# A change to a kernel

A Trainium2 kernel in raw Bass. Each change is traced through the code before it is run; then its result is given, and at the end why.

## The inputs

From the reference program:

~~~python
D_MODEL = 2048
BATCH = 1
SEQ = 256
DEPTH = 1
A_HEADS = 16
A_HEAD_DIM = 128
IDX_HEADS = 16
IDX_DIM = 64
INDEX_TOPK_MAX = 256
B_HEADS = 16
Q_LORA = 512
KV_LORA = 512
QK_NOPE = 128
QK_ROPE = 64
V_HEAD = 128
ROPE_THETA = 10000.0
D_FF = 5632
CONV_W = 3
PLE_DIM = 256
N_BRANCH = 2
Q_BLOCK = 128
DEEPNORM_ALPHA = (2.0 * DEPTH) ** 0.25
DEEPNORM_BETA = (8.0 * DEPTH) ** -0.25
LN_EPS = 1e-5
RMS_EPS = 1e-6
NEG = -1e30
SPLITS = (
    A_HEADS * A_HEAD_DIM,
    A_HEAD_DIM,
    A_HEAD_DIM,
    IDX_HEADS * IDX_DIM,
    IDX_DIM,
    IDX_HEADS,
    Q_LORA,
    KV_LORA,
    QK_ROPE,
    N_BRANCH * D_MODEL,
)
D_IN = sum(SPLITS)
kernel_name = "hybrid_dsa_mla_convffn_deepnorm_block"
_drawn_inputs = setup_inputs
def setup_inputs(seed: int = 0) -> dict:
    key = jax.random.key(seed)
    ks = jax.random.split(key, 24)
    f32 = jnp.float32
    nrm = lambda k, shape, fan_in, gain=1.0: jax.random.normal(k, shape, f32) * (gain * fan_in ** -0.5)
    L = DEPTH
    return {
        'x': jax.random.normal(ks[0], (BATCH, SEQ, D_MODEL), f32),
        'p': jax.random.normal(ks[1], (DEPTH, BATCH, SEQ, PLE_DIM), f32),
        'w_in': nrm(ks[2], (L, D_MODEL, D_IN), D_MODEL),
        'q_a_norm': 1.0 + 0.02 * jax.random.normal(ks[3], (L, Q_LORA), f32),
        'kv_a_norm': 1.0 + 0.02 * jax.random.normal(ks[4], (L, KV_LORA), f32),
        'w_uq': nrm(ks[5], (L, Q_LORA, B_HEADS, QK_NOPE + QK_ROPE), Q_LORA),
        'w_uk': nrm(ks[6], (L, KV_LORA, B_HEADS, QK_NOPE), KV_LORA),
        'w_uv': nrm(ks[7], (L, KV_LORA, B_HEADS, V_HEAD), KV_LORA),
        'w_branch_a': nrm(ks[8], (L, A_HEADS * A_HEAD_DIM, D_MODEL), A_HEADS * A_HEAD_DIM),
        'w_branch_b': nrm(ks[9], (L, B_HEADS * V_HEAD, D_MODEL), B_HEADS * V_HEAD),
        'w_o': nrm(ks[10], (L, D_MODEL, D_MODEL), D_MODEL, DEEPNORM_BETA),
        'ln1_g': 1.0 + 0.02 * jax.random.normal(ks[11], (L, D_MODEL), f32),
        'ln1_b': 0.02 * jax.random.normal(ks[12], (L, D_MODEL), f32),
        'w_up': nrm(ks[13], (L, D_MODEL, 2 * D_FF), D_MODEL),
        'conv_w': nrm(ks[14], (L, CONV_W, 2 * D_FF), CONV_W),
        'conv_b': 0.02 * jax.random.normal(ks[15], (L, 2 * D_FF), f32),
        'w_down': nrm(ks[16], (L, D_FF, D_MODEL), D_FF, DEEPNORM_BETA),
        'w_pg': nrm(ks[17], (L, D_MODEL, D_MODEL), D_MODEL),
        'b_pg': 0.02 * jax.random.normal(ks[18], (L, D_MODEL), f32),
        'w_pe': nrm(ks[19], (L, PLE_DIM, D_MODEL), PLE_DIM),
        'ln2_g': 1.0 + 0.02 * jax.random.normal(ks[20], (L, D_MODEL), f32),
        'ln2_b': 0.02 * jax.random.normal(ks[21], (L, D_MODEL), f32),
    }
def setup_inputs(seed=0):
    import zlib
    import numpy as np
    out = dict(_drawn_inputs(seed))
    spreads = {}
    factors = {'q_a_norm': 8.0,
     'kv_a_norm': 8.0,
     'ln1_g': 3.007,
     'ln1_b': 2.985,
     'conv_b': 7.559,
     'b_pg': 64.0,
     'ln2_g': 8.28,
     'ln2_b': 7.958}
    for name, (base, spread) in spreads.items():
        noise = np.random.default_rng([zlib.crc32(name.encode()), seed]).standard_normal(out[name].shape)
        drawn = base * np.exp(spread * noise) if base else spread * noise
        out[name] = __import__('jax').numpy.asarray(drawn.astype(out[name].dtype))
    for name, factor in factors.items():
        out[name] = (out[name] * factor).astype(out[name].dtype)
    return out
~~~

## The kernel

This version passes the check below. Parts that the changes do not touch are left out, as marked.

~~~python
from contextlib import ExitStack
import numpy as np
import concourse.bass as bass
from concourse import mybir
F32 = mybir.dt.float32
F32R = mybir.dt.float32r
ALU = mybir.AluOpType
ACT = mybir.ActivationFunctionType
AX_X = mybir.AxisListType.X
P = 128
S = 256
D = 2048
HEADS = 16
HD = 128
ROPE = 64
LORA = 512
TOPK = 64
FF = 5632
PLE = 256
ALPHA = 2.0 ** 0.25
LN_EPS = 1e-5
RMS_EPS = 1e-6
NEG = -1e30
# ... lines 24 to 26 left out
AHEAD = 3
BLK = 8
UNIT = BLK * P
DT = D // P
FT = FF // P
LT = LORA // P
N_FEAT = 20
T_KIDX, T_WIDX, T_KA, T_VA, T_QIDX, T_CQ, T_CKV = 0, 1, 2, 3, 4, 12, 16
SC = P + S
BLOCKS = ((0, 0, P), (1, P, S))
U_FEAT, U_QA, U_UQ, U_UK, U_UV = 2 * N_FEAT, 2 * DT, 12, 8, 8
U_GATE, U_BRANCH, U_PLE, U_O, U_PG, U_UP = 4 * DT, 4 * DT, 4, 2 * DT, 2 * DT, 4 * FT
U_DOWN_TILE = -(-FT // BLK)
# ... lines 40 to 48 left out
C_BPG = C_LN2B + DT
C_QN = C_BPG + DT
# ... lines 51 to 57 stand in the diff
LN_DVE, LN_POOL = (0, 1), (2, 3)
class Count:
    def __init__(self, start=0):
        self.base, self.k = start, 0
    @property
    def value(self):
        return self.base + self.k
    def add(self, n=1):
        self.k += n
def repeat(eng, times, body, *counts):
    starts = [c.value for c, _ in counts]
    with eng.Fori(0, times) as i:
        for (c, n), s in zip(counts, starts):
            c.base, c.k = i * n + s, 0
        body(i)
        assert all(c.k == n for c, n in counts), [(c.k, n) for c, n in counts]
    for (c, n), s in zip(counts, starts):
        c.base, c.k = s + times * n, 0
def hybrid_block(nc, stream, x_t, p_t, params, consts_stay, consts_early, masks, out):
    with ExitStack() as ctx:
        def sb(name, shape, dt=F32):
            return ctx.enter_context(nc.sbuf_tensor(name, shape, dt))
        def overlay(*items):
            with ExitStack() as phase:
                return [phase.enter_context(nc.sbuf_tensor(n, s, d)) for n, s, d in items]
# ... lines 83 to 87 left out
        par = sb("par", [P, N_PAR])
        kc = sb("kc", [P, K_STAY])
# ... lines 90 to 96 stand in the diff
            ("rel", [P, 2, SC], F32), ("qi_st", [P, S], F32), ("top8", [P, 2, 8], F32),
            ("cnt", [P, 2], F32), ("spare", [P, 1], F32))
        _, bias, prob, prob_t, qa_st, qn_st, qp_st, v_st, nmx, sm, rsm = overlay(
# ... lines 100 to 108 stand in the diff
            ("x_hl", [P, DT, 2 * S], F32R), ("qa", [P, DT, S], F32),
            ("qk", [P, 40, S], F32), ("v_mla", [P, 2, D], F32),
# ... lines 111 to 113 left out
        qp, qn, kn = (qk[:, a:b] for a, b in ((0, 8), (8, 24), (24, 40)))
        _, x_raw = overlay(gap("g2", 88), ("x_raw", [P, DT, S], F32))
        _, c_sq, c_std = overlay(gap("g2b", 88), ("c_sq", [P, 2, LT, S], F32), ("c_std", [P, 2, S], F32))
# ... lines 117 to 119 left out
        res, _, ple = overlay(("res", [P, DT, S], F32), gap("g5", 95), ("ple", [P, DT, S], F32))
# ... lines 121 to 124 left out
        bank = [ctx.enter_context(nc.psum_tensor(f"bank{i}", [P, 2 * S], F32)) for i in range(8)]
        def sem(name):
            return ctx.enter_context(nc.semaphore(name))
# ... lines 128 to 130 left out
        mm_done = sem("mm_done")
        half_done = sem("half_done")
        bank_free = sem("bank_free")
        par_in, kc_in, ke_in, caus_in, dist_in, p_in, res_in = (sem(n) for n in (
            "par_in", "kc_in", "ke_in", "caus_in", "dist_in", "p_in", "res_in"))
        x_in = [sem(f"x_in{c}") for c in range(4)]
        x_hi, x_lo = sem("x_hi"), sem("x_lo")
        pre_mm, pre_read = sem("pre_mm"), sem("pre_read")
        qi_staged, idx_mm, relu_done, idx_used = (sem(n) for n in (
            "qi_staged", "idx_mm", "relu_done", "idx_used"))
        rms_sq, rms_mm, rms_std, rms_n, rms_hi, rms_lo = (sem(n) for n in (
            "rms_sq", "rms_mm", "rms_std", "rms_n", "rms_hi", "rms_lo"))
        rot_mm, rot_read, rot_mul, rot_done = (sem(n) for n in (
            "rot_mm", "rot_read", "rot_mul", "rot_done"))
        q_staged, v_staged, sc_a, sc_b, nmx_ready, exp_done, prob_ready = (sem(n) for n in (
            "q_staged", "v_staged", "sc_a", "sc_b", "nmx_ready", "exp_done", "prob_ready"))
        tr_mm, pt_a, pt_b, pv_mm, o_out, gate_th = (sem(n) for n in (
# ... lines 148 to 158 stand in the diff
        def chunk(c):
            return res[:, 4 * c:4 * c + 4]
        def over_tiles(v):
            return v[:].rearrange("p (o s) -> p o s", o=1).to_broadcast([P, 4, S])
        block = ctx.enter_context(nc.Block())
# ... lines 164 to 170 stand in the diff
            sp.dma_start(ke[:], consts_early).then_inc(ke_in, 16)
            sp.dma_start(caus[:], masks[0]).then_inc(caus_in, 16)
            sp.dma_start(dist[:], masks[1]).then_inc(dist_in, 16)
# ... lines 174 to 191 left out
        def _(pe):
            U, T = Count(), Count()
# ... lines 194 to 197 left out
            def block_mm(s, c, b, x, first, last):
                w = slice(c * P, c * P + P)
                pe.matmul(bank[b][:], w_hi[:, s, w], x, start=first, stop=False)
                return pe.matmul(bank[b][:, S:2 * S], w_lo[:, s, w], x[:, 0:S], start=False, stop=last)
            def take_unit():
                pe.wait_ge(lo_done, U.value + 1)
            def take_bank(users=2):
                pe.wait_ge(bank_free, T.value + (3 - users))
            def unit_of_tile(s, b, x, k0, n=BLK, first=False, last=False, need=None):
# ... lines 207 to 209 left out
                for c in range(n):
                    if need:
                        need(k0 + c)
                    ins = block_mm(s, c, b, x[:, k0 + c], first and c == 0, last and c == n - 1)
                ins.then_inc(mm_done, 1)
                U.add()
                if last:
# ... lines 217 to 225 stand in the diff
            def each(sem_, n, start=0):
                def need(k):
# ... lines 228 to 230 left out
            STD = ((U, 4), (T, 2))
            x2 = (x_hl, x_hl)
            def tiles_split(sem_, start=0):
                def need(k):
# ... lines 235 to 241 stand in the diff
                        for t in range(per):
                            b = (s * per + t) % 4
                            take_bank(4)
                            for k in range(nk):
                                ins = block_mm(s, t * nk + k, b, x[:, k0 + k], k == 0, k == nk - 1)
# ... lines 247 to 252 stand in the diff
            pe.wait_ge(kc_in, 16)
            pe.wait_ge(ke_in, 16)
            pe.wait_ge(bank_free, 2 + 4)
# ... lines 256 to 261 left out
                      start=True, stop=True).then_inc(pre_mm, 1)
            J = Count()
# ... lines 264 to 292 stand in the diff
                    for tb in range(2):
                        o = bank[s % 2][:, tb * S:tb * S + S]
                        for k in range(LT):
# ... lines 296 to 299 left out
                            pe.matmul(o, c_hi, w_lo[:, s, w], start=False, stop=False)
                            ins = pe.matmul(o, c_lo, w_hi[:, s, w], start=False, stop=k == LT - 1)
# ... lines 302 to 314 stand in the diff
                    half_ = slice(ROPE * par_, ROPE * par_ + ROPE)
                    h = Hd.value
                    pe.wait_ge(q_staged, h + 1)
                    for q, c0, nk in BLOCKS:
                        ins = pe.matmul(bank[2][:, c0:c0 + nk], qa_st[:, q * P:q * P + P], ka_s[:, 0:nk],
# ... lines 320 to 340 left out
                    for m, v in enumerate((va, v_st)):
                        pe.matmul(bank[6 + par_][:, m * S:m * S + S], v[:, 0], prob_t[:, m, 0:S],
                                  start=True, stop=False)
                        ins = pe.matmul(bank[6 + par_][:, m * S + P:m * S + S], v[:, 1], prob_t[:, m, S:SC],
                                        start=False, stop=True)
                    ins.then_inc(pv_mm, 1)
                    Hd.add()
# ... lines 348 to 360 stand in the diff
            repeat(pe, FT, two_tiles((x1_hl, x1_hl)), *STD)
            def down(i):
                for s in range(2 * U_DOWN_TILE):
                    t, c = divmod(s, U_DOWN_TILE)
                    lastu = c == U_DOWN_TILE - 1
                    unit_of_tile(s % RING, t, act_hl, c * BLK, DOWN_LAST if lastu else BLK,
                                 first=c == 0, last=lastu, need=tiles_split(act_lo, 1) if t == 0 else None)
# ... lines 368 to 370 left out
        def _(act):
            U, T = Count(), Count()
# ... lines 373 to 379 left out
            def read_half(b, scale=1.0):
                act.wait_ge(mm_done, U.value + 1)
                act.wait_ge(bank_free, T.value + 1)
                act.activation(half[:, b % 2], bank[b][:, 0:S], ACT.Copy, scale=scale).then_inc(half_done, 1)
                T.add()
            def two_tiles(scale=1.0, before=None, after=None):
                def body(i):
# ... lines 387 to 408 stand in the diff
                               ).then_inc(x_hi, 1)
                if c < AHEAD:
                    act.wait_ge(loaded[c], 16)
                    act.activation(w_hi[:, c], raw[:, c], ACT.Copy).then_inc(hi_done, 1)
# ... lines 413 to 416 left out
            J = Count()
            def indexer(i):
                act.wait_ge(idx_mm, J.value + 2)
                for b in range(2):
# ... lines 421 to 456 stand in the diff
                    h = Hd.value
# ... lines 458 to 476 left out
                    act.activation(prob_t[:, 0], bank[4][:, 0:SC], ACT.Copy).then_inc(pt_a, 1)
                    read_half(1)
                    act.wait_ge(bank_free, T.value + 2)
                    act.activation(gate[:, i * 4 + 2 * par_ + 1], tmp[:, 1], ACT.Tanh, scale=0.5
# ... lines 481 to 522 stand in the diff
                    act.wait_ge(cv_done, 2 * J.value + 1)
                    act.wait_ge(cv_free, J.value + 1)
                    act.activation(th[:], cv[:, 0], ACT.Tanh, scale=0.5).then_inc(th_done, 1)
                    act.wait_ge(th_done, J.value + 1)
# ... lines 527 to 529 left out
            def down(final):
                def body(i):
                    n_s = 2 * U_DOWN_TILE
                    for s in range(n_s):
                        if not (final and s + AHEAD >= n_s):
                            split_hi_down(s)
                        U.add()
                        if s % U_DOWN_TILE == U_DOWN_TILE - 1:
                            read_half(s // U_DOWN_TILE)
                            squares(i, s // U_DOWN_TILE)
                return body
            def split_hi_down(s):
                n = DOWN_LAST if (s + AHEAD) % U_DOWN_TILE == U_DOWN_TILE - 1 else BLK
                v, turn = (s + AHEAD) % RING, (s + AHEAD) // RING
# ... lines 544 to 550 stand in the diff
        def _(dve):
            U, T, H, V = Count(), Count(), Count(), Count()
            dve.sem_inc(bank_free, 2)
            dve.sem_inc(idx_used, 2)
            dve.sem_inc(rot_done, 2)
            dve.sem_inc(o_out, 2)
            def step(ins):
                ins.then_inc(dve_step, 1)
                V.add()
            def steps_done():
                dve.wait_ge(dve_step, V.value)
            def sub(o, a, b):
                return dve.tensor_tensor(o, a, b, ALU.subtract)
            def stt(o, a, s, b, op0, op1):
                return dve.scalar_tensor_tensor(out=o, in0=a, scalar=s, in1=b, op0=op0, op1=op1)
# ... lines 566 to 571 left out
            def add_half(b, o, scale=1.0):
                dve.wait_ge(half_done, H.value + 1)
                stt(o, bank[b][:, S:2 * S], scale, half[:, b % 2], ALU.mult, ALU.add).then_inc(bank_free, 1)
                H.add()
                T.add()
            def tile_done():
                dve.wait_ge(bank_free, T.value + 2)
            def two_tiles(take, before=None):
                def body(i):
                    for s in range(4):
                        split_lo(s)
                        U.add()
                        if s % 2:
                            take(i, s // 2)
                return body
# ... lines 587 to 607 left out
            step(dve.tensor_tensor(kpe[:], kpe[:], tmp[:, 0], ALU.add))
            steps_done()
# ... lines 610 to 629 stand in the diff
                step(dve.reciprocal(c_std[:, n], c_std[:, n]))
                steps_done()
# ... lines 632 to 635 left out
            for n, t in enumerate((T_CQ, T_CKV)):
# ... lines 637 to 644 stand in the diff
            steps_done()
            step(dve.tensor_copy(work[:], score[:]))
            def topk_round():
                for q, c0, nk in BLOCKS:
                    steps_done()
                    dve.memset(spare[:], 0.0)
                    step(dve.max(top8[:, q], work[:, c0:c0 + nk]))
                    steps_done()
# ... lines 653 to 705 stand in the diff
                dve.wait_ge(gate_th, G.value + 1)
                add_half(b, tmp[:, b])
                G.add()
            G = Count()
# ... lines 710 to 764 left out
            def gated(i, b):
# ... lines 766 to 768 left out
                if b:
                    steps_done()
# ... lines 771 to 793 stand in the diff
                step(dve.reciprocal(rstd[:], rstd[:]))
                steps_done()
                dve.sem_inc(ln_rstd, 1)
# ... lines 797 to 816 left out
            def residual(i, b):
                add_half(b, tmp[:, b])
                tile_done()
                stt(res[:, i * 2 + b], res[:, i * 2 + b], ALPHA, tmp[:, b], ALU.mult, ALU.add).then_inc(res_tile, 1)
            repeat(dve, DT // 2, two_tiles(residual), *STD)
            norm(0, C_LN1G, C_LN1B)
# ... lines 823 to 840 stand in the diff
            steps_done()
# ... lines 842 to 854 left out
            def down(final):
                def body(i):
                    n_s = 2 * U_DOWN_TILE
                    for s in range(n_s):
                        if not (final and s + AHEAD >= n_s):
                            last = (s + AHEAD) % U_DOWN_TILE == U_DOWN_TILE - 1
                            split_lo(s, (DOWN_LAST if last else BLK) * P)
                        U.add()
                        if s % U_DOWN_TILE == U_DOWN_TILE - 1:
                            b = s // U_DOWN_TILE
                            t = i * 2 + b
                            add_half(b, tmp[:, b])
                            tile_done()
                            dve.tensor_tensor(res[:, t], res[:, t], tmp[:, b], ALU.add).then_inc(res_tile, 1)
                return body
# ... lines 870 to 873 left out
        def _(pool):
# ... lines 875 to 882 left out
            def step(ins):
                ins.then_inc(pool_step, 1)
                V.add()
            def steps_done():
                pool.wait_ge(pool_step, V.value)
            def rope(i):
                for s in range(4):
                    j = i * 4 + s
                    pool.wait_ge(rot_read, R.value + 1)
                    pool.tensor_tensor(tmp[:, s % 2], tmp[:, s % 2], ke[:, K_SIN:K_SIN + S], ALU.mult
                                       ).then_inc(rot_mul, 1)
# ... lines 894 to 900 stand in the diff
                for par_ in range(2):
# ... lines 902 to 906 left out
                    pool.wait_ge(pv_mm, i * 2 + (par_ + 1))
# ... lines 908 to 920 stand in the diff
            def norm(w):
                pool.wait_ge(ln_mean, w + 1)
                for c in LN_POOL:
                    step(pool.tensor_tensor(chunk(c), chunk(c), over_tiles(mean), ALU.subtract))
                steps_done()
                pool.wait_ge(ln_rstd, w + 1)
                for c in LN_POOL:
# ... lines 928 to 934 stand in the diff
            pool.sem_inc(act_lo, 1)
            def activate(j):
                pool.wait_ge(act_lo, J.value + 1)
# ... lines 938 to 946 left out
                pool.tensor_tensor(act_hl[:, j, S:2 * S], av[:], act_hl[:, j, 0:S].bitcast(F32), ALU.subtract
                                   ).then_inc(act_lo, 1)
# ... lines 949 to 955 stand in the diff
    q_a, k_a, v_a, q_idx, k_idx, w_idx, c_q, c_kv, k_pe, gates = (
# ... lines 957 to 973 left out
def constants():
# ... lines 975 to 989 left out
    dup_rot = np.zeros((P, P), np.float32)
# ... lines 991 to 997 stand in the diff
    import concourse.bacc as bacc
# ... lines 999 to 1005 left out
    down = np.zeros((DT, P, U_DOWN_TILE * BLK, P), w["w_down"].dtype)
    down[:, :, 0:FT] = w["w_down"].reshape(FT, P, DT, P).transpose(2, 1, 0, 3)
    down = down.reshape(DT, P, U_DOWN_TILE, UNIT).transpose(0, 2, 1, 3).reshape(-1, P, UNIT)
# ... lines 1009 to 1022 left out
    masks, stay, early = constants()
# ... lines 1024 to 1035 left out
~~~

## The check

Each version is built for the chip and then run in the instruction-level simulator with its race detector on. The run must end, and the outputs must be finite and agree with the reference within bounds. A version can fail by a data race, a semaphore race, a deadlock, NaN or inf, wrong values, a read of memory that it has not written, or a refusal by the build. The simulator fills memory that was never written with NaN and refuses most reads of bytes that still belong to an earlier tile. The race detector takes semaphore waits and drains, with what follows from them, as order. Queue order serves between TensorE's matmuls and transposes, except in the row-tile case below; on another engine it does not order a compute instruction's write after an earlier compute instruction's read, whatever the distance. It also counts as data races, when nothing orders them, two engines on one PSUM bank and 32-partition quadrant, reads included; two matmuls from different row tiles of one tiling mode into one bank and quadrant; and two Pool instructions in which different Q7 cores both read or both write the same 16 partitions, the cores being counted from each operand's start partition. A wait on an engine's compute instruction covers its earlier compute instructions. Most reads of SBUF or PSUM bytes last written under another tensor's name are refused, padding included.

## Change 1, to the kernel above

~~~diff
--- before.py
+++ after.py
@@ -51,7 +51,7 @@
 C_KVN = C_QN + LT
 C_EPS = C_KVN + LT
 N_PAR = C_EPS + 3
-K_IDENT, K_ONES = 0, P
+K_IDENT, K_MEAN = 0, P
 K_STAY = 2 * P
 K_COS, K_SIN, K_ROT, K_DUP, K_DUPROT = 0, S, 2 * S, 2 * S + P, 2 * S + 2 * P
 K_EARLY = 2 * S + 3 * P
@@ -90,7 +90,7 @@
         half = sb("half", [P, 2, S])
         tmp = sb("tmp", [P, 2, S])
         ident = kc[:, K_IDENT:K_IDENT + P]
-        ones = kc[:, K_ONES:K_ONES + P]
+        mean_of = kc[:, K_MEAN:K_MEAN + P]
         madd, dist, caus, ke, score, work, rel, qi_st, top8, cnt, spare = overlay(
             ("madd", [P, SC], F32), ("dist", [P, SC], F32), ("caus", [P, SC], F32),
             ("ke", [P, K_EARLY], F32), ("score", [P, SC], F32), ("work", [P, SC], F32),
@@ -100,9 +100,9 @@
             ("masks_", [P, 3 * SC], F32), ("bias", [P, SC], F32), ("prob", [P, 2, SC], F32),
             ("prob_t", [P, 2, SC], F32), ("qa_st", [P, S], F32), ("qn_st", [P, S], F32),
             ("qp_st", [P, S], F32), ("v_st", [P, 2, HD], F32), ("nmx", [P, 2, 2], F32), ("sm", [P, 4], F32), ("rsm", [P, 4], F32))
-        p_raw, p_hl, merged, sq, rows, mean, var, rstd = overlay(
+        p_raw, p_hl, merged, sq, rows, spare_, mean, var, rstd = overlay(
             ("p_raw", [P, 2, S], F32), ("p_hl", [P, 2, 2 * S], F32R), ("merged", [P, S], F32),
-            ("sq", [P, 2, S], F32), ("rows", [P, 2, S], F32), ("mean", [P, S], F32),
+            ("sq", [P, 2, S], F32), ("rows", [P, 2, S], F32), ("spare_", [P, 1], F32), ("mean", [P, S], F32),
             ("var", [P, S], F32), ("rstd", [P, S], F32))
         sb("scratch", [P, 16 * 256 + 128])
         x_hl, qa, qk, v_mla, ka_s, kpe, va, wix, _, feat, c_hl = overlay(
@@ -148,11 +148,11 @@
             "tr_mm", "pt_a", "pt_b", "pv_mm", "o_out", "gate_th"))
         o_hi, o_lo, m_lo, p_hi, p_lo = (sem(n) for n in ("o_hi", "o_lo", "m_lo", "p_hi", "p_lo"))
         row_added = [sem("row_added"), sem("square_added")]
-        res_tile, sq_done, ln_mm, ln_mean, ln_var, ln_std, ln_rstd, ln_pool, ln_aff, x1_hi, x1_lo = (
-            sem(n) for n in ("res_tile", "sq_done", "ln_mm", "ln_mean", "ln_var", "ln_std", "ln_rstd",
+        res_tile, sq_done, ln_mm, ln_msq, ln_mean, ln_var, ln_std, ln_rstd, ln_pool, ln_aff, x1_hi, x1_lo = (
+            sem(n) for n in ("res_tile", "sq_done", "ln_mm", "ln_msq", "ln_mean", "ln_var", "ln_std", "ln_rstd",
                              "ln_pool", "ln_aff", "x1_hi", "x1_lo"))
-        pg_sum, pg_th, cv_done, cv_free, th_done, sig_done, act_lo = (sem(n) for n in (
-            "pg_sum", "pg_th", "cv_done", "cv_free", "th_done", "sig_done", "act_lo"))
+        pg_th, pg_sig, cv_done, cv_free, th_done, sig_done, act_lo = (sem(n) for n in (
+            "pg_th", "pg_sig", "cv_done", "cv_free", "th_done", "sig_done", "act_lo"))
         pool_step = sem("pool_step")
         dve_step = sem("dve_step")
         out_done = sem("out_done")
@@ -164,7 +164,6 @@
         @block.sync
         def _(sp):
             for c in range(4):
-                sp.dma_start(x_raw[:, 4 * c:4 * c + 4], x_t[:, 4 * c:4 * c + 4]).then_inc(x_in[c], 16)
                 sp.dma_start(raw[:, c], stream[c]).then_inc(loaded[c], 16)
             sp.dma_start(par[:], params).then_inc(par_in, 16)
             sp.dma_start(kc[:], consts_stay).then_inc(kc_in, 16)
@@ -217,9 +216,9 @@
                     T.add()
             def two_tiles(xs, before=None, needs=(None, None)):
                 def body(i):
-                    if before:
-                        before(i)
                     for s in range(4):
+                        if before and s % 2 == 0:
+                            before(i)
                         unit_of_tile(s, s // 2, xs[s // 2], BLK * (s % 2), first=s % 2 == 0,
                                      last=s % 2 == 1, need=needs[s // 2])
                 return body
@@ -235,7 +234,7 @@
                     if k % 4 == 0:
                         pe.wait_ge(sem_, k + 4 + start)
                 return need
-            def tiles_of_unit(x, k0, nk, per):
+            def tiles_of_unit(x, k0, nk, per, after=None):
                 def body(i):
                     for s in range(4):
                         take_unit()
@@ -247,6 +246,8 @@
                             T.add()
                         ins.then_inc(mm_done, 1)
                         U.add()
+                        if after:
+                            after(i, s)
                 return body
             two_tiles(x2, needs=(each(x_lo, 4), None))(0)
             repeat(pe, N_FEAT // 2 - 1, two_tiles(x2), *STD)
@@ -264,29 +265,35 @@
             def indexer(i):
                 pe.wait_ge(qi_staged, J.value + 1)
                 pe.wait_ge(relu_done, 2 * J.value + 2)
-                for b in range(2):
-                    h = slice(ROPE * b, ROPE * b + ROPE)
-                    key = feat[h, T_KIDX if b == 0 else T_WIDX]
-                    for q, c0, nk in BLOCKS:
+                for q, c0, nk in BLOCKS:
+                    for b in range(2):
+                        h = slice(ROPE * b, ROPE * b + ROPE)
+                        key = feat[h, T_KIDX if b == 0 else T_WIDX]
                         ins = pe.matmul(bank[4 + b][:, c0:c0 + nk], qi_st[h, q * P:q * P + P],
                                         key[:, 0:nk], start=True, stop=True)
                 ins.then_inc(idx_mm, 1)
                 J.add()
             pe.wait_ge(bank_free, 2 + 12)
-            repeat(pe, 4, two_tiles(x2, indexer), *STD, (J, 1))
+            repeat(pe, 4, two_tiles(x2, indexer), *STD, (J, 2))
             pe.wait_ge(pre_read, 1)
             for n in range(2):
                 pe.wait_ge(rms_sq, n + 1)
                 for t in range(LT):
-                    ins = pe.matmul(bank[6 + n][:, 0:S], ones, c_sq[:, n, t], start=t == 0, stop=t == LT - 1)
+                    ins = pe.matmul(bank[6 + n][:, 0:S], mean_of, c_sq[:, n, t], start=t == 0, stop=t == LT - 1)
                 ins.then_inc(rms_mm, 1)
-            repeat(pe, 4, two_tiles(x2, indexer), *STD, (J, 1))
+            repeat(pe, 4, two_tiles(x2), *STD)
             pe.wait_ge(bank_free, T.value + 2)
             pe.wait_ge(rms_lo, 1)
             repeat(pe, U_UQ // 4, tiles_of_unit(c_hl, 0, LT, 2), (U, 4), (T, 8))
             pe.wait_ge(rms_lo, 2)
-            repeat(pe, U_UK // 4, tiles_of_unit(c_hl, LT, LT, 2), (U, 4), (T, 8))
-            def values_and_rope(i):
+            J = Count()
+            def rotate(i, s):
+                pe.wait_ge(rot_done, J.value + 1)
+                pe.matmul(bank[4 + s % 2][:, 0:S], ke[:, K_ROT:K_ROT + P],
+                          qp[:, i * 4 + s], start=True, stop=True).then_inc(rot_mm, 1)
+                J.add()
+            repeat(pe, U_UK // 4, tiles_of_unit(c_hl, LT, LT, 2, rotate), (U, 4), (T, 8), (J, 4))
+            def values(i):
                 for s in range(4):
                     take_unit()
                     take_bank()
@@ -302,13 +309,7 @@
                     ins.then_inc(mm_done, 1)
                     U.add()
                     T.add()
-                    pe.wait_ge(rot_done, J.value + 1)
-                    pe.matmul(bank[4 + s % 2][:, 0:S], ke[:, K_ROT:K_ROT + P],
-                              qp[:, i * 4 + s], start=True, stop=True).then_inc(rot_mm, 1)
-                    J.add()
-            J = Count()
-            pe.wait_ge(bank_free, T.value + 2)
-            repeat(pe, U_UV // 4, values_and_rope, (U, 4), (T, 4), (J, 4))
+            repeat(pe, U_UV // 4, values, (U, 4), (T, 4))
             Hd = Count()
             def heads(i):
                 for par_ in range(2):
@@ -348,13 +349,25 @@
             pe.wait_ge(pre_read, 2)
             repeat(pe, HEADS // 2, heads, (U, 8), (T, 4), (Hd, 2))
             repeat(pe, DT, two_tiles((oa_hl, ob_hl), needs=(each(o_lo, 4), each(o_lo, 4, 4))), *STD)
-            pe.wait_ge(bank_free, T.value + 2)
             pe.wait_ge(p_lo, 1)
-            tiles_of_unit(p_hl, 0, 2, 4)(0)
+            for s in range(4):
+                take_unit()
+                if s == 1:
+                    pe.wait_ge(bank_free, T.value - 4 + 2)
+                for t in range(4):
+                    if s > 1:
+                        take_bank(8)
+                    for k in range(2):
+                        ins = block_mm(s, t * 2 + k, (4 + 4 * s + t) % 8, p_hl[:, k], k == 0, k == 1)
+                    T.add()
+                ins.then_inc(mm_done, 1)
+                U.add()
             def norm_sums(w):
-                for n in range(2):
-                    pe.wait_ge(row_added[n], DT * (w + 1) + 2)
-                    pe.matmul(bank[6 + n][:, 0:S], ones, rows[:, n], start=True, stop=True).then_inc(ln_mm, 1)
+                for n, (done, last) in enumerate(((res_tile, res[:, DT - 1]), (sq_done, sq[:, 1]))):
+                    pe.wait_ge(row_added[n], (DT - 1) * (w + 1) + 2)
+                    pe.matmul(bank[6 + n][:, 0:S], mean_of, rows[:, n], start=True, stop=False)
+                    pe.wait_ge(done, DT * (w + 1))
+                    pe.matmul(bank[6 + n][:, 0:S], mean_of, last, start=False, stop=True).then_inc(ln_mm, 1)
             repeat(pe, DT // 2, two_tiles((m_hl, m_hl), needs=(tiles_split(m_lo), None)), *STD)
             norm_sums(0)
             repeat(pe, DT // 2, two_tiles((x1_hl, x1_hl), needs=(each(x1_lo, 4), None)), *STD)
@@ -387,22 +400,26 @@
                     for s in range(4):
                         split_hi(s)
                         U.add()
-                        if s == 1 and before:
+                        if s % 2 and before:
                             before(i)
                         if s % 2:
                             read_half(s // 2, scale)
                             if after:
                                 after(i, s // 2)
                 return body
-            def tiles_of_unit(per):
+            def tiles_of_unit(per, banks=4, b0=0, after=None):
                 def body(i):
                     for s in range(4):
                         split_hi(s)
                         U.add()
                         for t in range(per):
-                            read_half((s * per + t) % 4)
+                            read_half((b0 + s * per + t) % banks)
+                        if after:
+                            after(s)
                 return body
             STD = ((U, 4), (T, 2))
+            for c in range(4):
+                act.dma_start(x_raw[:, 4 * c:4 * c + 4], x_t[:, 4 * c:4 * c + 4]).then_inc(x_in[c], 16)
             for c in range(4):
                 act.wait_ge(x_in[c], 16)
                 act.activation(x_hl[:, 4 * c:4 * c + 4, 0:S], x_raw[:, 4 * c:4 * c + 4], ACT.Copy
@@ -421,36 +438,38 @@
                     act.wait_ge(idx_used, 2 * J.value + 1 + b)
                     act.activation(rel[:, b], bank[4 + b][:, 0:SC], ACT.Relu).then_inc(relu_done, 1)
                 J.add()
-            repeat(act, 4, two_tiles(before=indexer), *STD, (J, 1))
+            repeat(act, 4, two_tiles(before=indexer), *STD, (J, 2))
             act.wait_ge(par_in, 16)
             for n in range(2):
                 act.wait_ge(rms_mm, n + 1)
                 k = SCALE_B ** 2 if n == 0 else 1.0
                 e = C_EPS + (2 if n == 0 else 1)
-                act.activation(c_std[:, n], bank[6 + n][:, 0:S], ACT.Sqrt, scale=1.0 / (LORA * k),
+                act.activation(c_std[:, n], bank[6 + n][:, 0:S], ACT.Sqrt, scale=D / (LORA * k),
                                bias=par[:, e:e + 1]).then_inc(rms_std, 1)
             for n, t in enumerate((T_CQ, T_CKV)):
                 act.wait_ge(rms_n, LT * (n + 1))
                 act.activation(c_hl[:, LT * n:LT * n + LT, 0:S], feat[:, t:t + LT], ACT.Copy
                                ).then_inc(rms_hi, 1)
-            repeat(act, 4, two_tiles(before=indexer), *STD, (J, 1))
-            repeat(act, (U_UQ + U_UK) // 4, tiles_of_unit(2), (U, 4), (T, 8))
+            repeat(act, 4, two_tiles(), *STD)
+            R = Count()
+            def read_rotation(s):
+                act.wait_ge(rot_mm, R.value + 1)
+                act.wait_ge(rot_done, R.value + 1)
+                act.activation(tmp[:, s % 2], bank[4 + s % 2][:, 0:S], ACT.Copy).then_inc(rot_read, 1)
+                R.add()
+            repeat(act, U_UQ // 4, tiles_of_unit(2), (U, 4), (T, 8))
+            repeat(act, U_UK // 4, tiles_of_unit(2, after=read_rotation), (U, 4), (T, 8), (R, 4))
             def values(i):
                 for s in range(4):
                     split_hi(s)
                     U.add()
-                    act.wait_ge(rot_mm, R.value + 1)
-                    act.wait_ge(rot_done, R.value + 1)
-                    act.activation(tmp[:, s % 2], bank[4 + s % 2][:, 0:S], ACT.Copy).then_inc(rot_read, 1)
-                    R.add()
                     act.wait_ge(mm_done, U.value + 1)
                     act.activation(v_mla[:, :, bass.ds(i * (4 * S) + s * S, S)],
                                    bank[s % 2][:].rearrange("p (b n) -> p b n", b=2), ACT.Copy
                                    ).then_inc(bank_free, 1)
                     T.add()
-            R = Count()
             act.wait_ge(bank_free, T.value + 2)
-            repeat(act, U_UV // 4, values, (U, 4), (T, 4), (R, 4))
+            repeat(act, U_UV // 4, values, (U, 4), (T, 4))
             Hd = Count()
             def heads(i):
                 for par_ in range(2):
@@ -481,42 +500,48 @@
                                    ).then_inc(gate_th, 1)
                     Hd.add()
             repeat(act, HEADS // 2, heads, (U, 8), (T, 4), (Hd, 2))
+            act.wait_ge(pv_mm, HEADS + 1)
+            act.dma_start(p_raw[:], p_t).then_inc(p_in, 16)
             act.wait_ge(mm_done, U.value + 1)
             act.wait_ge(o_out, HEADS + 2)
             for src, dst in ((qa, oa_hl), (qn, ob_hl)):
                 for c in range(4):
                     act.activation(dst[:, 4 * c:4 * c + 4, 0:S], src[:, 4 * c:4 * c + 4], ACT.Copy
                                    ).then_inc(o_hi, 1)
-            act.wait_ge(pv_mm, HEADS + 1)
-            act.dma_start(p_raw[:], p_t).then_inc(p_in, 16)
+            act.wait_ge(p_in, 16)
+            act.activation(p_hl[:, :, 0:S], p_raw[:], ACT.Copy).then_inc(p_hi, 1)
             repeat(act, DT, two_tiles(0.5), *STD)
             act.dma_start(res[:], x_t).then_inc(res_in, 16)
-            act.wait_ge(p_in, 16)
-            act.activation(p_hl[:, :, 0:S], p_raw[:], ACT.Copy).then_inc(p_hi, 1)
-            tiles_of_unit(4)(0)
-            N = Count()
+            tiles_of_unit(4, 8, 4)(0)
+            N, A = Count(), Count()
             def squares(i, b):
                 act.wait_ge(res_tile, N.value + 1)
-                act.wait_ge(row_added[1], N.value + 1)
+                act.wait_ge(row_added[1], A.value + 1)
+                A.add()
                 act.activation(sq[:, b], res[:, i * 2 + b], ACT.Square).then_inc(sq_done, 1)
                 N.add()
             def norm(w):
-                act.wait_ge(ln_mm, 2 * w + 1)
-                act.activation(mean[:], bank[6][:, 0:S], ACT.Copy, scale=1.0 / D).then_inc(ln_mean, 1)
+                act.activation(spare_[:], par[:, C_EPS:C_EPS + 1], ACT.Sqrt)
+                act.wait_ge(ln_mean, w + 1)
+                act.activation(var[:], mean[:], ACT.Square).then_inc(ln_msq, 1)
                 act.wait_ge(ln_var, w + 1)
                 act.activation(rstd[:], rstd[:], ACT.Sqrt, bias=par[:, C_EPS:C_EPS + 1]).then_inc(ln_std, 1)
-            repeat(act, DT // 2, two_tiles(after=squares), *STD, (N, 2))
+            repeat(act, DT // 2, two_tiles(after=squares), *STD, (N, 2), (A, 2))
             norm(0)
+            A.base = A.base - 1
             for c in range(4):
                 act.wait_ge(ln_aff, c + 1)
                 t = slice(4 * c, 4 * c + 4)
                 act.activation(x1_hl[:, t, 0:S], res[:, t], ACT.Copy).then_inc(x1_hi, 1)
             G = Count()
-            def pg_tanh(i, b):
-                act.wait_ge(pg_sum, G.value + 1)
-                act.activation(tmp[:, b], tmp[:, b], ACT.Tanh, scale=0.5).then_inc(pg_th, 1)
+            def pg_sigmoid(i, b):
+                act.wait_ge(bank_free, T.value + 2)
+                act.activation(tmp[:, b], tmp[:, b], ACT.Tanh, scale=0.5,
+                               bias=par[:, bass.ds(i * 2 + (C_BPG + b), 1)]).then_inc(pg_th, 1)
+                act.wait_ge(pg_th, G.value + 1)
+                act.activation(tmp[:, b], tmp[:, b], ACT.Copy, scale=0.5, bias=0.5).then_inc(pg_sig, 1)
                 G.add()
-            repeat(act, DT // 2, two_tiles(after=pg_tanh), *STD, (G, 2))
+            repeat(act, DT // 2, two_tiles(after=pg_sigmoid), *STD, (G, 2))
             J = Count()
             def silu_tanh(i, b):
                 if b == 1:
@@ -544,7 +569,7 @@
                 act.wait_ge(loaded[v], (U.value - s) * (16 // RING) + 16 * (turn + 1))
                 act.wait_ge(mm_done, U.value + 1)
                 act.activation(w_hi[:, v, 0:n * P], raw[:, v, 0:n * P], ACT.Copy).then_inc(hi_done, 1)
-            repeat(act, DT // 2 - 1, down(False), (U, 2 * U_DOWN_TILE), (T, 2), (N, 2))
+            repeat(act, DT // 2 - 1, down(False), (U, 2 * U_DOWN_TILE), (T, 2), (N, 2), (A, 2))
             down(True)(DT // 2 - 1)
             norm(1)
         @block.vector
@@ -610,20 +635,17 @@
             dve.sem_inc(pre_read, 1)
             J = Count()
             def q_and_indexer(i, b):
-                add_half(b, qa[:, i * 2 + b + qa0[0]])
-                if b == 0:
-                    return
-                for b in range(2):
-                    dve.wait_ge(relu_done, 2 * J.value + 3 + b)
-                    dve.wait_ge(idx_used, 2 * J.value + 2 + b)
+                add_half(b, qa[:, i * 2 + b])
+                for e in range(2):
+                    dve.wait_ge(relu_done, 2 * J.value + 3 + e)
+                    dve.wait_ge(idx_used, 2 * J.value + 2 + e)
                     for q, c0, nk in BLOCKS:
-                        ins = stt(score[:, c0:c0 + nk], rel[:, b, c0:c0 + nk],
-                                  wix[:, q, bass.ds(i * 2 + (qa0[0] + b), 1)],
+                        ins = stt(score[:, c0:c0 + nk], rel[:, e, c0:c0 + nk],
+                                  wix[:, q, bass.ds(i * 4 + (2 * b + e), 1)],
                                   score[:, c0:c0 + nk], ALU.mult, ALU.add)
                     ins.then_inc(idx_used, 1)
                 J.add()
-            qa0 = [0]
-            repeat(dve, 4, two_tiles(q_and_indexer), *STD, (J, 1))
+            repeat(dve, 4, two_tiles(q_and_indexer), *STD, (J, 2))
             dve.wait_ge(par_in, 16)
             for n, t in enumerate((T_CQ, T_CKV)):
                 dve.wait_ge(rms_std, n + 1)
@@ -637,8 +659,7 @@
                 dve.wait_ge(rms_hi, n + 1)
                 k = slice(LT * n, LT * n + LT)
                 sub(c_hl[:, k, S:2 * S], feat[:, t:t + LT], f32(c_hl[:, k, 0:S])).then_inc(rms_lo, 1)
-            qa0 = [8]
-            repeat(dve, 4, two_tiles(q_and_indexer), *STD, (J, 1))
+            step(dve.tensor_scalar(par[:, C_BPG:C_BPG + DT], par[:, C_BPG:C_BPG + DT], 0.5, None, ALU.mult))
             dve.wait_ge(caus_in, 16)
             dve.wait_ge(idx_used, 2 + HEADS)
             step(dve.tensor_tensor(score[:], score[:], caus[:], ALU.add))
@@ -653,53 +674,56 @@
                     dve.memset(spare[:], 0.0)
                     step(dve.match_replace(out=work[:, c0:c0 + nk], in_to_replace=top8[:, q],
                                            in_values=work[:, c0:c0 + nk], imm_value=-3e38))
-            def latent_tiles(base, rounds_at):
+            def q_and_topk(i, b):
+                add_half(b, qa[:, i * 2 + (DT // 2 + b)])
+                topk_round()
+            repeat(dve, 4, two_tiles(q_and_topk), *STD, (V, 8))
+            steps_done()
+            gt, eq = rel[:, 0], rel[:, 1]
+            for q, c0, nk in BLOCKS:
+                c = slice(c0, c0 + nk)
+                step(dve.tensor_scalar(gt[:, c], score[:, c], top8[:, q, 7:8], None, ALU.is_gt))
+                step(dve.tensor_scalar(eq[:, c], score[:, c], top8[:, q, 7:8], None, ALU.is_equal))
+            steps_done()
+            for q, c0, nk in BLOCKS:
+                c = slice(c0, c0 + nk)
+                step(dve.tensor_reduce(cnt[:, q:q + 1], gt[:, c], AX_X, ALU.add))
+                step(dve.tensor_tensor_scan(work[:, c], eq[:, c], eq[:, c], 0.0, ALU.add, ALU.max))
+            steps_done()
+            step(dve.tensor_scalar(cnt[:], cnt[:], -1.0, float(TOPK), ALU.mult, ALU.add))
+            steps_done()
+            for q, c0, nk in BLOCKS:
+                c = slice(c0, c0 + nk)
+                step(stt(work[:, c], work[:, c], cnt[:, q:q + 1], eq[:, c], ALU.is_le, ALU.mult))
+            steps_done()
+            step(dve.tensor_tensor(work[:], work[:], gt, ALU.add))
+            steps_done()
+            step(dve.tensor_scalar(work[:], work[:], -1.0, -NEG, ALU.add, ALU.mult))
+            steps_done()
+            step(dve.tensor_tensor(madd[:], work[:], caus[:], ALU.add))
+            steps_done()
+            R = Count()
+            def latent_tiles(base, rope):
                 def body(i):
                     for s in range(4):
                         split_lo(s)
                         U.add()
                         for t in range(2):
                             add_half((2 * s + t) % 4, qk[:, i * 8 + (base + 2 * s + t)])
-                        if s in rounds_at:
-                            topk_round()
+                        if rope:
+                            j = i * 4 + s
+                            dve.wait_ge(rot_mul, 2 * R.value + 2)
+                            dve.tensor_tensor(qp[:, j], qp[:, j], tmp[:, s % 2], ALU.add).then_inc(rot_done, 1)
+                            R.add()
                 return body
-            repeat(dve, U_UQ // 4, latent_tiles(0, (0, 2)), (U, 4), (T, 8), (H, 8), (V, 8))
-            repeat(dve, U_UK // 4, latent_tiles(24, (1,)), (U, 4), (T, 8), (H, 8), (V, 4))
-            steps_done()
-            gt, eq = rel[:, 0], rel[:, 1]
-            for q, c0, nk in BLOCKS:
-                c = slice(c0, c0 + nk)
-                step(dve.tensor_scalar(gt[:, c], score[:, c], top8[:, q, 7:8], None, ALU.is_gt))
-                step(dve.tensor_scalar(eq[:, c], score[:, c], top8[:, q, 7:8], None, ALU.is_equal))
-            steps_done()
-            for q, c0, nk in BLOCKS:
-                c = slice(c0, c0 + nk)
-                step(dve.tensor_reduce(cnt[:, q:q + 1], gt[:, c], AX_X, ALU.add))
-                step(dve.tensor_tensor_scan(work[:, c], eq[:, c], eq[:, c], 0.0, ALU.add, ALU.max))
-            steps_done()
-            step(dve.tensor_scalar(cnt[:], cnt[:], -1.0, float(TOPK), ALU.mult, ALU.add))
-            steps_done()
-            for q, c0, nk in BLOCKS:
-                c = slice(c0, c0 + nk)
-                step(stt(work[:, c], work[:, c], cnt[:, q:q + 1], eq[:, c], ALU.is_le, ALU.mult))
-            steps_done()
-            step(dve.tensor_tensor(work[:], work[:], gt, ALU.add))
-            steps_done()
-            step(dve.tensor_scalar(work[:], work[:], -1.0, -NEG, ALU.add, ALU.mult))
-            steps_done()
-            step(dve.tensor_tensor(madd[:], work[:], caus[:], ALU.add))
-            steps_done()
+            repeat(dve, U_UQ // 4, latent_tiles(0, False), (U, 4), (T, 8), (H, 8))
+            repeat(dve, U_UK // 4, latent_tiles(24, True), (U, 4), (T, 8), (H, 8), (R, 4))
             def values(i):
                 for s in range(4):
                     split_lo(s)
                     U.add()
                     T.add()
-                    j = i * 4 + s
-                    dve.wait_ge(rot_mul, 2 * R.value + 2)
-                    dve.tensor_tensor(qp[:, j], qp[:, j], tmp[:, s % 2], ALU.add).then_inc(rot_done, 1)
-                    R.add()
-            R = Count()
-            repeat(dve, U_UV // 4, values, (U, 4), (T, 4), (R, 4))
+            repeat(dve, U_UV // 4, values, (U, 4), (T, 4))
             Hd = Count()
             dve.wait_ge(dist_in, 16)
             def gate_tile(b):
@@ -771,23 +795,24 @@
                     step(dve.tensor_tensor(merged[:], tmp[:, 0], tmp[:, 1], ALU.add))
                     steps_done()
                     split_tile(m_hl, i, merged[:], m_lo)
-            repeat(dve, DT, two_tiles(gated), *STD, (V, 4))
             dve.wait_ge(p_hi, 1)
             sub(p_hl[:, :, S:2 * S], p_raw[:], f32(p_hl[:, :, 0:S])).then_inc(p_lo, 1)
+            repeat(dve, DT, two_tiles(gated), *STD, (V, 4))
             for s in range(4):
                 split_lo(s)
                 U.add()
                 for t in range(4):
-                    add_half(t, ple[:, 4 * s + t])
+                    add_half((4 + 4 * s + t) % 8, ple[:, 4 * s + t])
             dve.wait_ge(m_lo, DT)
             def norm(w, c_g, c_b):
-                dve.wait_ge(ln_mean, w + 1)
-                step(dve.tensor_tensor(var[:], mean[:], mean[:], ALU.mult))
-                steps_done()
+                dve.wait_ge(ln_mm, 2 * w + 1)
+                dve.tensor_copy(mean[:], bank[6][:, 0:S]).then_inc(ln_mean, 1)
+                dve.wait_ge(ln_msq, w + 1)
                 dve.wait_ge(ln_mm, 2 * w + 2)
-                step(stt(var[:], bank[7][:, 0:S], 1.0 / D, var[:], ALU.mult, ALU.subtract))
+                step(dve.tensor_tensor(var[:], bank[7][:, 0:S], var[:], ALU.subtract))
                 steps_done()
                 dve.tensor_scalar(rstd[:], var[:], 0.0, None, ALU.max).then_inc(ln_var, 1)
+                dve.wait_ge(ln_mean, w + 1)
                 for c in LN_DVE:
                     step(sub(chunk(c), chunk(c), over_tiles(mean)))
                 dve.wait_ge(ln_std, w + 1)
@@ -823,18 +848,18 @@
             G = Count()
             def embed(i, b):
                 add_half(b, tmp[:, b])
-                tile_done()
-                t = i * 2 + b
-                dve.tensor_scalar(tmp[:, b], tmp[:, b], par[:, bass.ds(i * 2 + (C_BPG + b), 1)], None, ALU.add
-                                  ).then_inc(pg_sum, 1)
-                G.add()
-                dve.wait_ge(pg_th, G.value)
-                step(dve.tensor_scalar(tmp[:, b], tmp[:, b], 0.5, 0.5, ALU.mult, ALU.add))
-                steps_done()
-                step(dve.tensor_tensor(tmp[:, b], tmp[:, b], ple[:, t], ALU.mult))
-                steps_done()
-                step(stt(res[:, t], res[:, t], ALPHA, tmp[:, b], ALU.mult, ALU.add))
-            repeat(dve, DT // 2, two_tiles(embed), *STD, (G, 2), (V, 6))
+                if b == 0:
+                    return
+                for b in range(2):
+                    t = i * 2 + b
+                    dve.wait_ge(pg_sig, G.value + 1)
+                    G.add()
+                    step(dve.tensor_tensor(tmp[:, b], tmp[:, b], ple[:, t], ALU.mult))
+                for b in range(2):
+                    t = i * 2 + b
+                    steps_done()
+                    step(stt(res[:, t], res[:, t], ALPHA, tmp[:, b], ALU.mult, ALU.add))
+            repeat(dve, DT // 2, two_tiles(embed), *STD, (G, 2), (V, 4))
             steps_done()
             J = Count()
             step(dve.memset(u[:, :, 0:2], 0.0))
@@ -894,7 +919,7 @@
                     pool.tensor_tensor(qp[:, j], qp[:, j], ke[:, K_COS:K_COS + S], ALU.mult
                                        ).then_inc(rot_mul, 1)
                     R.add()
-            repeat(pool, U_UV // 4, rope, (R, 4))
+            repeat(pool, U_UK // 4, rope, (R, 4))
             pool.wait_ge(rot_done, 2 + 8)
             pool.wait_ge(bank_free, 2 + N_FEAT + DT + 40 + U_UV)
             with pool.Fori(0, HEADS // 2) as i:
@@ -908,13 +933,20 @@
                     pool.tensor_copy(v_st[:], v_mla[:, :, bass.ds(i * (2 * HD) + par_ * HD, HD)]
                                      ).then_inc(v_staged, 1)
             A = Count()
-            def add_rows(i):
-                for b in range(2):
-                    for n, (done, new) in enumerate(((res_tile, res[:, i * 2 + b]), (sq_done, sq[:, b]))):
-                        pool.wait_ge(row_added[n], A.value + 2)
-                        pool.wait_ge(done, A.value + 1)
-                        pool.tensor_tensor(rows[:, n], rows[:, n], new, ALU.add).then_inc(row_added[n], 1)
-                    A.add()
+            def add_row(t, b):
+                for n, (done, new) in enumerate(((res_tile, res[:, t]), (sq_done, sq[:, b]))):
+                    pool.wait_ge(row_added[n], A.value + 2)
+                    pool.wait_ge(done, A.value + 1 + W[0])
+                    pool.tensor_tensor(rows[:, n], rows[:, n], new, ALU.add).then_inc(row_added[n], 1)
+                A.add()
+            def add_rows(w):
+                def body(i):
+                    for b in range(2):
+                        add_row(i * 2 + b, b)
+                W[0] = w
+                repeat(pool, DT // 2 - 1, body, (A, 2))
+                add_row(DT - 2, 0)
+            W = [0]
             def clear_rows():
                 step(pool.memset(rows[:], 0.0))
                 steps_done()
@@ -928,7 +960,7 @@
                     pool.tensor_tensor(chunk(c), chunk(c), over_tiles(rstd), ALU.mult).then_inc(ln_pool, 1)
             pool.wait_ge(m_lo, DT)
             clear_rows()
-            repeat(pool, DT // 2, add_rows, (A, 2))
+            add_rows(0)
             norm(0)
             J = Count()
             pool.sem_inc(cv_free, 1)
@@ -949,7 +981,7 @@
                 J.add()
             repeat(pool, FT, activate, (J, 1), (V, 3))
             clear_rows()
-            repeat(pool, DT // 2, add_rows, (A, 2))
+            add_rows(1)
             norm(1)
 def feature_tiles(w_in):
     at = np.cumsum([0, HEADS * HD, HD, HD, HEADS * ROPE, ROPE, HEADS, LORA, LORA, ROPE, 2 * D])
@@ -991,7 +1023,7 @@
     for i in range(P):
         dup[ROPE + i % ROPE, i] = 1.0
         dup_rot[ROPE:, i] = rot[i // ROPE * ROPE:i // ROPE * ROPE + ROPE, i]
-    stay = np.concatenate([np.eye(P, dtype=np.float32), np.ones((P, P), np.float32)], axis=1)
+    stay = np.concatenate([np.eye(P, dtype=np.float32), np.full((P, P), 1.0 / D, np.float32)], axis=1)
     early = np.concatenate([cos, sin, rot, dup, dup_rot], axis=1)
     return masks, stay, early
 def kernel(**inputs):
~~~

### Trace

1. Hunks, in order.
- `K_ONES` becomes `K_MEAN`; `ones` becomes `mean_of`, holding 1/D.
- The third overlay gains `spare_`, which shifts `mean`, `var`, `rstd`.
- Semaphores: `ln_msq` and `pg_sig` are added, `pg_sum` goes.
- The x loads move from SP to ACT.
- PE: `before` runs at s=0 and s=2. The indexer runs q outer over banks 4/5, with 8 calls in the first repeat only. Rotation moves into the UK loop (banks 4/5). PLE uses 8 banks. `norm_sums` adds the last tile by a second matmul into banks 6/7.
- ACT: indexer at s=1 and s=3, rms scale D/(LORA*k), rotation reads, earlier p load and split, squares with a separate `A`, a new `norm`, and `pg_sigmoid`.
- DVE: indexer twice per trip, halved `par` BPG columns, top-k in the second q repeat, rope in UK, `p_lo` earlier, a new `norm`, and paired `embed`.
- Pool: rope count, and `add_rows` over 15 tiles.
- Host: the constant becomes 1/D.

2. Scales. The rms sum now carries 1/D, and `scale=D / (LORA * k)` restores 1/(LORA*k). For LayerNorm, bank 6 is the mean and bank 7 the mean square, so `bank[7] - var` with `var = mean^2` is right.

3. Overlay. In bytes, `p_raw` is 0-2048, `p_hl` to 6144, `merged` to 7168, `sq` to 9216, `rows` to 11264, then `spare_` and 3072 for the rest, about 14.4 KB. `scratch` covers 16896, so it fits. `spare_` is only written; its input `par` was loaded by DMA and waited for.

4. Indexer counts. Call J on PE waits `relu_done` >= 2J+2 (2 are preset). J=0 passes. J=1 at s=2 needs 4, which ACT gives at s=1 before `read_half(0)`. ACT at s=3 needs `idx_used` >= 3, given by DVE's first take. J=7 uses heads 14 and 15: `i * 4 + (2 * b + e)` with i=3 gives 12..15. In total `idx_used` is 2+16, matching `2 + HEADS`. The two row tiles use different banks, 4 and 5. The staging lines for `qi_st` are left out; the total of 8 calls is unchanged.

5. Top-k. Two rounds per trip over four trips is 8 rounds, which is 64 values. Each round takes 4 steps, so (V, 8) holds. Every max and replace is preceded by `steps_done()`.

6. Rotation. J=0 in UK reads `qp[:, 0]`, written in UQ trip 0. By then `take_bank(4)` has waited well past 8 UQ tiles. Bank 4+s%2 is reused under `rot_done` >= J+1, so rotation J-2 has finished, its ACT read included. DVE waits `rot_mul` >= 2R+2 before adding. Two trips of four give 8, matching Pool's `2 + 8`.

7. Does the removed PE wait before `values` open a bank? The first `take_bank()` needs T+1, so tiles up to T-2 are done, and bank 0's last user is T-4. Could increments from DVE and ACT mix in `bank_free`? ACT keeps `act.wait_ge(bank_free, T.value + 2)` before its first one, so all DVE increments come earlier.

8. PLE. Banks run 4-7, 0-3, 4-7, 0-3. At s=0 no bank wait stands, but `p_lo` follows `p_hi`, and those follow the heads on DVE and ACT. s=1 waits T0+2, so all earlier tiles are out. s=2 waits T0+3+t, which is tile t of s=0 evacuated; s=3 waits T0+7+t likewise. `p_hl` lies over `dist`, `caus` and `bias`; ACT waits `pv_mm` >= 17 before the load and the split.

9. `embed`. ACT waits `bank_free` >= T+2 after `T.add()`, so tmp is complete. It waits its own `pg_th` between tanh and the affine. tanh(0.5x + 0.5b) uses the halved columns, which match. DVE's next write of tmp[:,1] follows `half_done` for a tile whose last unit was split after the previous trip's last `stt`; tmp[:,0] is covered by `steps_done()`. V is 4 per trip.

10. Row counters. Pool adds 15 tiles per norm: `row_added` goes 2 to 17 to 32, equal to `(DT - 1) * (w + 1) + 2`. For w=1 the first add waits `done` >= 15+1+1 = 17, the first new tile. ACT's `A.base - 1` gives 15, and tile 2 of that phase waits 18, so one new add is done. These counts close.

11. Who may still be reading the last tile when a norm begins? The old Pool `add_rows` waited `sq_done` for all 16 tiles, and the old ACT `norm` produced `ln_mean` itself after its squares. Both ties are gone, so the new path for w=0 needs following.
- DVE writes `res[:, 15]` and raises `res_tile` to 16.
- ACT: `act.wait_ge(res_tile, N.value + 1)` with N=15, then Square reads `res[:, 15]` and raises `sq_done` to 16.
- PE: waits `row_added[0]` >= 17 and `res_tile` >= 16, then the bank 6 matmul raises `ln_mm` to 1. It waits for `sq_done` 16 only afterwards, for bank 7.
- DVE: `dve.wait_ge(ln_mm, 2 * w + 1)`, then `tensor_copy(mean...)` raises `ln_mean` to 1.
- Pool: `add_row(DT - 2, 0)` needs `sq_done` >= 15 only. Then `pool.wait_ge(ln_mean, w + 1)` and `tensor_tensor(chunk(c), chunk(c), over_tiles(mean), ALU.subtract)` for c in (2, 3).

Chunk 3 is tiles 12..15, so Pool writes `res[:, 15]` in place.

12. Does anything order ACT's read of tile 15 before that write? `sq_done` 16 reaches only PE's second sum. `ln_msq`, which would cover the Square, is waited by DVE only after it has raised `ln_mean`. Pool's next wait on that chain, `ln_rstd`, stands after the subtractions. ACT and Pool have separate instruction streams, and the Trainium skill says engines run in parallel and synchronize only through semaphores. Chunk 2 going first makes the overlap unlikely in time, but adds no order. The read and the write are unordered. If Pool won, the mean square would also be wrong.

13. The neighbours of that access. PE's own read of `res[:, 15]` is before `ln_mm` 1, so it is ordered before Pool. DVE's chunks 0 and 1 follow `ln_msq`, hence the squares. Tile 14 is covered by `sq_done` >= 15. For w=1 the same gap recurs at tile 15 (`sq_done` 32 is not waited by Pool).

14. Weighing. Counts, banks and values close on the printed lines, and no cycle of waits appears. The missing order between ACT's Square of the last residual tile and Pool's in-place mean subtraction holds on every schedule as an absent edge, and the race detector judges by edges. The forecast is a data race on `res[:, 15]`, met first in norm 0.

Verdict before the run: it fails with a data race (chance of passing: 6 in 100).

### Result

The version failed with a data race.

~~~text
RaceCondition: Single-core race (core 0)
WRITE(res) without proper synchronization with prior op READ(res) which is Activation instruction #624, but this WRITE is only synchronized with Activation instructions through #623.
Prior Instruction I-2819 : ACT Activation out=[dt.float32@sq_set+256:[[512, 128], [1, 256]]] in=[dt.float32@res_set:R[Activation_tmp_2817][[4096, 128], [1, 256]], 0, 1, 0] func=ActivationFunctionType.Square  update:S[sq_done]++1
Current Instruction I-4784 :  PL TensorTensor out=[dt.float32@res_set+3072:[[4096, 128], [1, 1024]]] in=[dt.float32@res_set+3072:[[4096, 128], [1, 1024]], dt.float32@mean_set:[[256, 128], [0, 4], [1, 256]]] op=AluOpType.subtract  update:S[pool_step]++1
~~~

## Trying a fix

Steps 11 and 12 found this: ACT #624, writing `sq_set+256`, is the Square of tile 15; Pool's I-4784, at `res_set+3072`, subtracts over tiles 12 to 15, ordered only through #623. Pool's `norm` must wait for `sq_done`, for both values of `w`.

~~~diff
--- before.py
+++ after.py
@@ -953,4 +953,5 @@
             def norm(w):
                 pool.wait_ge(ln_mean, w + 1)
+                pool.wait_ge(sq_done, DT * (w + 1))
                 for c in LN_POOL:
                     step(pool.tensor_tensor(chunk(c), chunk(c), over_tiles(mean), ALU.subtract))
~~~

The count 16 is reached only by the Square of tile 15, and 32 by the last Square of the second norm, so Pool's in-place subtraction follows each read. ACT raises `sq_done` before it waits for `ln_mean`, so no cycle arises. No count or space changes. Later `sq_done` increments follow the counted ones on ACT. What remains is a second fault after norm 0, in the `embed` pairing or norm 1, which this stop may have hidden. Chance of passing: 84 in 100.

The patched version passed the check.

The run confirms that the added wait cures the race and that no other fault stops this check; the patched version was not run on a chip. The wait stands before both of Pool's subtractions, so chunk 2, tiles 8 to 11, also gives up its overlap with the last Square, which only chunk 3 needs to follow. Waiting for `ln_msq` at `w + 1` in Pool's `norm` would serve too, with more order.

## Why change 1 failed

The deciding rule is the check's: waits and drains, with what follows from them, make the order, and a wait on an engine's compute instruction covers its earlier compute instructions. The wait that admits Pool rests on PE's first sum, which follows `res_tile` but not the last `sq_done`. Before the change, Pool added all 16 squares, and ACT itself raised `ln_mean` after them. The Trainium skill's overview calls unsynchronized access by parallel engines a real hazard, so a chip could square partly centred values; not run.

The trace in hindsight. The forecast was right, and steps 11 and 12 decided it. Step 13's recurrence in norm 1 follows from the code: Pool's last add there waits for `sq_done` at 31, not 32; the patched version covers both norms.

Step 4's two presets of `relu_done` and the staging of `qi_st`, and what step 8's 17 for `pv_mm` covers, rest on left-out lines. The pass of the patched version settles the doubts about banks, rotation, `tmp` and row counters for the simulator.

To carry over. When a reduction's last tile is taken out of one engine's loop and summed elsewhere, list the waits that left with it, and check that every write over that tile in place is still ordered after each other reader, by a wait on it or by what follows from other waits; the reader here is the Square behind `sq_done`.
